# A change to a kernel

A Trainium2 kernel in raw Bass. Each change is traced through the code before it is run; then its result is given, and at the end why.

## The inputs

From the reference program:

~~~python
D_MODEL = 1024
BATCH = 1
SEQ = 256
DEPTH = 2
CTX_LEN = 256
GRID_W = 64
ROPE_BASE = 10000.0
EPS = 1e-6
DA_HEADS = 4
DA_DIM = 64
DA_VDIM = 2 * DA_DIM
Q_BLOCK = 128
SW_HEADS = 8
SW_KV_HEADS = 2
SW_GROUP = SW_HEADS // SW_KV_HEADS
SW_DIM = 64
WINDOW = 128
RT_HEADS = 4
RT_KDIM = 64
RT_VDIM = 128
RT_CHUNK = 128
BRANCH_W = 512
N_BRANCH = 3
SPLIT_SIZES = (
    DA_HEADS * 2 * DA_DIM, DA_HEADS * 2 * DA_DIM, DA_HEADS * DA_VDIM,
    SW_HEADS * SW_DIM, SW_KV_HEADS * SW_DIM, SW_KV_HEADS * SW_DIM,
    RT_HEADS * RT_KDIM, RT_HEADS * RT_KDIM, RT_HEADS * RT_VDIM,
    RT_HEADS * RT_VDIM,
    N_BRANCH * D_MODEL,
)
D_IN = sum(SPLIT_SIZES)
N_EXPERTS = 16
N_GROUPS = 4
EXPERTS_PER_GROUP = N_EXPERTS // N_GROUPS
TOP_K = 2
D_EXPERT = 512
kernel_name = "hybrid_diffusion_trunk_diffattn_swa_retnet_groupmoe"
_drawn_inputs = setup_inputs
def setup_inputs(seed: int = 0) -> dict:
    key = jax.random.key(seed)
    ks = jax.random.split(key, 24)
    nrm = lambda k, shape, s: jax.random.normal(k, shape, jnp.float32) * s
    L, D, E, F = DEPTH, D_MODEL, N_EXPERTS, D_EXPERT
    gamma_logit = jnp.log(2.0 ** (5.0 + jnp.arange(RT_HEADS, dtype=jnp.float32)) - 1.0)
    return {
        "x": nrm(ks[0], (BATCH, SEQ, D), 1.0),
        "c": nrm(ks[1], (BATCH, D), 1.0),
        "ctx": nrm(ks[2], (BATCH, CTX_LEN, D), 1.0),
        "c_ctx": nrm(ks[3], (D,), 1.0),
        "w_ada": nrm(ks[4], (L, D, 6 * D), 0.5 * D ** -0.5),
        "b_ada": nrm(ks[5], (L, 6 * D), 0.01),
        "norm_mix_g": 1.0 + nrm(ks[6], (L, D), 0.05),
        "norm_ffn_g": 1.0 + nrm(ks[7], (L, D), 0.05),
        "w_in": nrm(ks[8], (L, D, D_IN), D ** -0.5),
        "diff_lambda": nrm(ks[9], (L, 4, DA_DIM), 0.1),
        "diff_subln_g": 1.0 + nrm(ks[10], (L, DA_VDIM), 0.05),
        "swa_sink": nrm(ks[11], (L, SW_HEADS), 0.5),
        "ret_decay": gamma_logit + nrm(ks[12], (L, 2, RT_HEADS), 0.1),
        "ret_gn_g": 1.0 + nrm(ks[13], (L, RT_HEADS * RT_VDIM), 0.05),
        "w_branch": nrm(ks[14], (L, N_BRANCH, BRANCH_W, D), BRANCH_W ** -0.5),
        "w_out": nrm(ks[15], (L, D, D), D ** -0.5),
        "router_w": nrm(ks[16], (D, E), D ** -0.5),
        "router_b": nrm(ks[17], (E,), 0.01),
        "w_exp_gate": nrm(ks[18], (L, E, D, F), D ** -0.5),
        "w_exp_up": nrm(ks[19], (L, E, D, F), D ** -0.5),
        "w_exp_down": nrm(ks[20], (L, E, F, D), F ** -0.5),
        "final_g": 1.0 + nrm(ks[21], (D,), 0.05),
    }
def setup_inputs(seed=0):
    import zlib
    import numpy as np
    out = dict(_drawn_inputs(seed))
    spreads = {}
    factors = {'swa_sink': 8.0}
    for name, (base, spread) in spreads.items():
        noise = np.random.default_rng([zlib.crc32(name.encode()), seed]).standard_normal(out[name].shape)
        drawn = base * np.exp(spread * noise) if base else spread * noise
        out[name] = jnp.asarray(drawn.astype(out[name].dtype))
    for name, factor in factors.items():
        out[name] = (out[name] * factor).astype(out[name].dtype)
    return out
~~~

## The kernel

This version passes the check below. Parts that the changes do not touch are left out, as marked.

~~~python
import math
from contextlib import ExitStack
import numpy as np
import concourse.bass as bass
from concourse import mybir
ALU = mybir.AluOpType
ACT = mybir.ActivationFunctionType
AX = mybir.AxisListType
F32 = mybir.dt.float32
BF16 = mybir.dt.bfloat16
I32 = mybir.dt.int32
P = 128
D = 1024
KD = D // P
SEQ = 256
CTX = 256
TOK = CTX + SEQ
NT = TOK // P
XT = CTX // P
DEPTH = 2
GRID_W = 64
EPS = 1e-6
HD = 64
SCALE = HD ** -0.5
DA_H, SW_H, SW_KV, RT_H = 4, 8, 2, 4
WINDOW = P
BW = 512
KB = BW // P
# ... lines 29 to 32 left out
COLS = 256
# ... lines 34 to 38 left out
MODS = 6 * KD
# ... lines 40 to 46 stand in the diff
TAB = 384
def shape_constants():
# ... lines 49 to 51 left out
    rows, cols = (t // GRID_W).astype(np.float32), (t % GRID_W).astype(np.float32)
# ... lines 53 to 75 left out
    return c, r.reshape(P, 8 * TAB)
# ... lines 77 to 83 stand in the diff
    at = 0
# ... lines 85 to 90 left out
        last[s] = key
# ... lines 92 to 95 left out
        ada = iter(range(DIRECT if l == 0 else 0, ADA_TILES))
# ... lines 97 to 101 left out
        ada = iter(range(ADA_TILES))
# ... lines 103 to 117 left out
        at = 2 * first
# ... lines 119 to 123 left out
        self.engine, self.sem, self.n = engine, sem, 0
# ... lines 125 to 128 left out
class Moe:
    def __init__(self, sem, name):
# ... lines 131 to 135 left out
        self.silu = sem(name + "_silu_ready")
# ... lines 137 to 143 left out
        self.rows = sem(name + "_rows_in")
        self.y = sem(name + "_y_out")
def trunk(nc, x, c, ctx, c_ctx, w_ada, b_ada, norm_mix_g, norm_ffn_g, w_in, diff_lambda, diff_subln_g,
          swa_sink, ret_decay, ret_gn_g, w_branch, w_out, router_w, router_b, w_exp_gate, w_exp_up,
# ... lines 148 to 154 stand in the diff
    gate_v = w_exp_gate.rearrange("l e (k p) c -> l e p k c", p=P)
    up_v = w_exp_up.rearrange("l e (k p) c -> l e p k c", p=P)
    down_v = w_exp_down.rearrange("l e (k p) c -> l e p k c", p=P)
# ... lines 158 to 164 stand in the diff
        def sb(name, cols, dt=F32):
            return stack.enter_context(nc.sbuf_tensor(name, [P, cols], dt))
        def sem(name):
            return stack.enter_context(nc.semaphore(name))
        res = sb("residual", NT * D)[:, :].rearrange("p (t d) -> p t d", t=NT)
        hT = sb("hT", KD * TOK)[:, :].rearrange("p (k t) -> p k t", k=KD)
# ... lines 171 to 181 stand in the diff
        lgwork = sb("lgwork", 4 * DEPTH * 2 * RT_H)[:, :].rearrange("p (a n) -> p a n", a=4)
        rw = sb("rw", KD * EXPERTS)[:, :].rearrange("p (k e) -> p k e", e=EXPERTS)
# ... lines 184 to 198 left out
        tri_ones = sb("tri_ones", 2 * P, BF16)
# ... lines 200 to 208 left out
        arena = sb("arena", ARENA)
        def region(at, n):
            assert at + n <= ARENA
            return arena[:, at:at + n]
        def chunks(at, k, n=TOK):
            return region(at, k * n).rearrange("p (k t) -> p k t", k=k)
# ... lines 215 to 224 left out
        yT = chunks(2048, KD)
# ... lines 226 to 241 stand in the diff
        ffn_row = chunks(18944, 4, D)
# ... lines 243 to 246 left out
        mix_tmp = region(16896, D)
# ... lines 248 to 275 stand in the diff
        xn_turned, h_act, h_dve = sem("xn_turned"), sem("h_kept_act"), sem("h_kept_dve")
# ... lines 277 to 281 left out
        o_ready, o_kept = sem("o_ready"), sem("o_kept")
# ... lines 283 to 293 left out
        picked = [sem(f"results_of_tile{i}_in") for i in range(NT)]
        x_done, f_ready, out_done = sem("x_done"), sem("final_ready"), sem("out_done")
        y_scaled = sem("y_scaled")
        moe = Moe(sem, "moe")
# ... lines 298 to 304 stand in the diff
        rows_of = [1 if first_tile(l) else 2 for l in range(DEPTH)]
        def before(counts, l):
            return sum(counts[:l])
        def projections(l):
            lo = first_tile(l) * P
# ... lines 310 to 329 left out
            rows(CG, cg, BW, first_tile(l), "silu")
            return out
        jobs = [projections(l) for l in range(DEPTH)]
        n_act = [sum(j[6] != "dve" for j in js) for js in jobs]
        n_dve = [sum(j[6] == "dve" for j in js) for js in jobs]
        n_rope = [sum(j[6] in ("rope", "bk") for j in js) for js in jobs]
# ... lines 336 to 352 left out
        n_units = [len(u) for u in units]
# ... lines 354 to 361 left out
        def slot(n):
            s = slots[n][0]
            return ring[:, s * TILE:(s + 1) * TILE]
        def kview(n):
            return slot(n).rearrange("p (k c) -> p k c", k=KD)
        def wide(n):
            return slot(n)[:, 0:KB * COLS].rearrange("p (k c) -> p k c", k=KB)
        def expert_slot(s, k):
# ... lines 370 to 385 stand in the diff
                return (gate_ready if kind == "gate" else br_ready,
# ... lines 387 to 396 left out
        def _(sp):
# ... lines 398 to 404 stand in the diff
                    return in_v[l, :, :, GATES + COLS * j:GATES + COLS * (j + 1)]
                if kind == "branch":
                    return branch_v[l, j // 4, j % 4]
                return out_v[l, j]
            def load(n):
# ... lines 410 to 434 stand in the diff
                    mod_row(l, cnd, 4, ffn_row[:, cnd, :], ffn_in)
# ... lines 436 to 440 left out
                def first_expert(j):
                    for half in range(2):
                        sp.wait_ge(*multiplied(in_slot_before(l, 2 * ws[j] + half)))
# ... lines 444 to 489 left out
            sp.dma_start(fg_row, final_g.partition_broadcast(P)).then_inc(fg_in, 16)
            for t in range(XT, NT):
                sp.wait_ge(f_ready, t - XT + 1)
                sp.dma_start(out[0, P * (t - XT):P * (t - XT + 1), :], h_tok[:, t, :]).then_inc(out_done, 16)
            sp.wait_ge(out_done, 16 * (NT - XT))
        @block.tensor
        def _(pe):
            def product(dst, pairs):
                last = None
                for i, (a, b) in enumerate(pairs):
# ... lines 500 to 530 stand in the diff
            for l in range(DEPTH):
                t0 = first_tile(l)
                lo = t0 * P
                for u in range(NORM):
# ... lines 535 to 540 stand in the diff
                    for i in range(2):
                        last = pe.transpose(ps[:, u % 4, P * i:P * (i + 1)],
                                            xn[:, 2 * cnd + i, P * k:P * (k + 1)], ident)
# ... lines 544 to 549 stand in the diff
                for i, (wt, form, at, width, dst, tok, keep) in enumerate(jobs[l]):
# ... lines 551 to 563 left out
                    def rotate(i, raw):
                        pe.wait_ge(*kept_by(l, i))
                        if rope >= 2:
                            pe.wait_ge(rope_done, rope - 1)
# ... lines 568 to 572 left out
                    pending = (i, dst) if keep in ("rope", "bk") else None
                    if i + 1 == len(jobs[l]) or jobs[l][i + 1][0] != wt:
                        if l == 0:
# ... lines 576 to 583 stand in the diff
                    g = base + i
# ... lines 585 to 628 left out
                def outputs(i):
# ... lines 630 to 655 left out
                    last.then_inc(o_ready, 1)
                pe.wait_ge(proj_act, before(n_act, l + 1))
                pe.wait_ge(proj_dve, before(n_dve, l + 1))
# ... lines 659 to 665 stand in the diff
# ... lines 666 to 671 left out
                pe.wait_ge(o_kept, base + n_units[l])
                for b_n, b in enumerate(BRANCH_ORDER):
                    if b != 1:
                        pe.wait_ge(fin_done, 2 * l + b_n)
# ... lines 676 to 683 left out
                    for m in range(KD):
# ... lines 685 to 696 left out
                        if m == 0:
                            pe.wait_ge(oT_ready, 12 * l + 4 * b_n + 4)
                        if v >= 2:
                            pe.wait_ge(y_acc, v - 1)
                        wb = wide(branch_n)
# ... lines 702 to 709 stand in the diff
# ... lines 710 to 717 left out
                def router(t):
                    pe.wait_ge(h2_act, before(nq, l) + t - t0 + 1)
# ... lines 720 to 724 left out
                for t in range(t0, NT):
# ... lines 726 to 736 left out
                    if t > t0:
# ... lines 738 to 745 stand in the diff
# ... lines 746 to 754 left out
# ... lines 755 to 762 stand in the diff
# ... lines 763 to 806 left out
                with pe.If(largest > CAP):
# ... lines 808 to 811 left out
                    with pe.Fori(0, EXPERTS) as e:
                        with pe.Fori(1, ROUNDS) as r:
# ... lines 814 to 819 left out
# ... lines 820 to 855 stand in the diff
                for t in range(of, to):
# ... lines 857 to 866 left out
            def tile_done(l, i):
                act.wait_ge(x_done, before(nq, l) + i + 1)
            for l in range(DEPTH):
# ... lines 870 to 873 left out
                for cnd in range(2):
                    squares(ready, junk, XT * cnd, XT * (cnd + 1))
# ... lines 876 to 881 stand in the diff
                    act.wait_ge(xn_turned, NORM * l + u + 1)
                    act.activation(hT[:, k, 2 * P * cnd:2 * P * (cnd + 1)], ps[:, u % 4, 0:2 * P], ACT.Identity,
# ... lines 884 to 889 stand in the diff
                def powers(h):
                    if h == 0:
                        act.wait_ge(ret_in, 16 * (l + 1))
# ... lines 893 to 899 left out
# ... lines 900 to 905 stand in the diff
                    if keep == "silu":
# ... lines 907 to 914 stand in the diff
# ... lines 915 to 919 left out
                    if i >= 2 and units[l][i - 2][0] == "c":
                        act.wait_ge(o_ready, g - 1)
# ... lines 922 to 928 left out
                def keep_turned(i):
# ... lines 930 to 935 left out
                    act.activation(probT[:, 0:n], ps[:, 4, 0:n], ACT.Copy).then_inc(pt_act, 1)
# ... lines 937 to 939 left out
                for i in range(n_units[l]):
                    if i + 1 < n_units[l]:
# ... lines 942 to 947 stand in the diff
                        act.activation(r[:, t0:NT, :], a[:, t0:NT, :], ACT.Sqrt, bias=eps[:, :], scale=1.0 / P)\
                           .then_inc(fin_std, 1)
                for b_n, b in enumerate(BRANCH_ORDER):
                    for j in range(KB):
                        act.wait_ge(o_turned, 12 * l + 4 * b_n + j + 1)
                        src = ps[:, 4 + j % 2, P * t0:TOK]
                        dst = oT[b][:, j, P * t0:TOK]
                        if b == 1:
                            ins = act.activation(dst, src, ACT.Copy)
# ... lines 957 to 972 left out
                def keep_h2(t):
                    act.wait_ge(h2_turned, 2 * (before(nq, l) + t - t0) + 2)
                    act.activation(hT[:, 4:8, P * t:P * (t + 1)],
                                   ps[:, (2 * (t - t0) + 1) % 4, :].rearrange("p (k t) -> p k t", k=4),
                                   ACT.Copy).then_inc(h2_act, 1)
# ... lines 978 to 982 left out
# ... lines 983 to 990 stand in the diff
                                   ACT.Copy).then_inc(m.rowsT_act, 1)
                def expert(m, k, next_rows, y_before):
                    act.wait_ge(m.gate, k)
                    act.activation(silu_e[0:CAP, :], ps[0:CAP, 0, :], ACT.Silu).then_inc(m.silu, 1)
# ... lines 995 to 1024 left out
        def _(dve):
            step = Steps(dve, dve_step)
# ... lines 1027 to 1035 stand in the diff
                step(dve.tensor_tensor(lt, lv[:, :, 0, :], lv[:, :, 1, :], ALU.mult))
# ... lines 1037 to 1053 left out
                step(dve.scalar_tensor_tensor(out=acc, in0=acc, scalar=1.0, in1=s_, op0=ALU.add, op1=ALU.mult))
# ... lines 1055 to 1116 stand in the diff
                    dve.wait_ge(xn_turned, NORM * l + u + 1)
# ... lines 1118 to 1128 left out
                def roped(dst, is_bk, n):
# ... lines 1130 to 1134 left out
                    if is_bk:
                        dve.wait_ge(rope_done, n + 1)
                        for kv in range(SW_KV):
                            for half in range(2):
# ... lines 1139 to 1145 stand in the diff
                        out_ap = dst[:, tok] if form == "T" else dst[:, tok, 0:width]
# ... lines 1147 to 1151 left out
                    pending = (dst, keep == "bk") if keep in ("rope", "bk") else None
                    tile_ends = i + 1 == len(jobs[l]) or jobs[l][i + 1][0] != wt
# ... lines 1154 to 1165 stand in the diff
                    g = base + i
# ... lines 1167 to 1170 left out
                    if kind == "c":
                        if i >= 2:
                            dve.wait_ge(o_ready, g - 1)
# ... lines 1174 to 1279 left out
                for b_n, b in enumerate(BRANCH_ORDER):
                    for m in range(KD):
# ... lines 1282 to 1287 left out
                        else:
                            part = ytmp[:, v % 2, 0:TOK - lo]
                            dve.wait_ge(y_acc, v - 1)
                            step(dve.tensor_tensor(part, sg, br, ALU.mult))
                            dve.tensor_tensor(y, y, part, ALU.add).then_inc(y_acc, 1)
                        if b_n == 0 and m == 1:
# ... lines 1294 to 1301 stand in the diff
                                    ps[:, 2 * (t - t0) % 4, :].rearrange("p (k t) -> p k t", k=4)).then_inc(h2_dve, 1)
                dve.wait_ge(g1_in, 16 * before(rows_of, l + 1))
                for t in range(t0, NT):
                    cnd = int(t >= XT)
# ... lines 1306 to 1362 left out
                    step(dve.tensor_reduce(dest[:, 0:n, j:j + 1], flat(rt_a), AX.X, ALU.add))
# ... lines 1364 to 1373 stand in the diff
                       .then_inc(m.rowsT_dve, 1)
                def expert(m, k, next_rows, y_before):
                    dve.wait_ge(m.silu, k)
# ... lines 1377 to 1420 left out
            for t in range(XT, NT):
                dve.wait_ge(std_ready, roots(DEPTH, t - XT + 1))
                step(dve.reciprocal(rstd[:, t:t + 1], rstd[:, t:t + 1]))
                dve.scalar_tensor_tensor(out=h_tok[:, t, :], in0=res[:, t, :], scalar=rstd[:, t:t + 1],
# ... lines 1425 to 1430 stand in the diff
            pool.dma_start(list_d.rearrange("(p n) o -> p (n o)", p=P), zero_i[:, :]).then_inc(zeroed, 16)
            pool.wait_ge(ids_ready, 1)
            pool.wait_ge(zeroed, 16)
            def gather(m, k, rows):
                pool.dma_start(idx_i[0:CAP, :], rows, allow_slow_non_contiguous=True).then_inc(m.idx, 16)
                pool.wait_ge(m.idx, k * 16)
                pool.sem_inc(pool_step, 1)
                pool.indirect_dma_start(out=rows_e[0:CAP, :], out_offset=None, in_=h_d,
                                        in_offset=bass.IndirectOffsetOnAxis(ap=idx_i[0:CAP, 0:1], axis=0))\
                    .then_inc(m.rows, 16)
            def pick(l, results):
                for i in range(nq[l]):
                    for j in range(2):
                        pool.indirect_dma_start(out=y_tok[:, i, j, :], out_offset=None, in_=results,
                                                in_offset=bass.IndirectOffsetOnAxis(
# ... lines 1446 to 1476 left out
    shape = (P, n, width)
# ... lines 1478 to 1501 left out
~~~

## The check

Each version is built for the chip and then run in the instruction-level simulator with its race detector on. The run must end, and the outputs must be finite and agree with the reference within bounds. A version can fail by a data race, a semaphore race, a deadlock, NaN or inf, wrong values, a read of memory that it has not written, or a refusal by the build. The simulator fills memory that was never written with NaN and refuses most reads of bytes that still belong to an earlier tile. The race detector takes semaphore waits and drains, with what follows from them, as order. Queue order serves between TensorE's matmuls and transposes, except in the row-tile case below; on another engine it does not order a compute instruction's write after an earlier compute instruction's read, whatever the distance. It also counts as data races, when nothing orders them, two engines on one PSUM bank and 32-partition quadrant, reads included; two matmuls from different row tiles of one tiling mode into one bank and quadrant; and two Pool instructions in which different Q7 cores both read or both write the same 16 partitions, the cores being counted from each operand's start partition. A wait on an engine's compute instruction covers its earlier compute instructions. Most reads of SBUF or PSUM bytes last written under another tensor's name are refused, padding included.

## Change 1, to the kernel above

~~~diff
--- before.py
+++ after.py
@@ -40,7 +40,9 @@
 AQ, AK, AV, BQ, BK, BV, CQ, CK, CV, CG, GATES = (int(v) for v in np.cumsum(
     [0, 512, 512, 512, 512, 128, 128, 256, 256, 512, 512]))
 W_IN_TILES = GATES // COLS
-ADA_TILES = MODS * P // COLS
+ADA_GROUPS = 3
+ADA_TILES = ADA_GROUPS * KD
+ADA_W = MODS * P // ADA_GROUPS
 DIRECT = 8
 C_ID, C_COS, C_SIN, C_PERM, C_TRI, C_ONE, C_MUP, C_MLO, C_E, C_PRI, C_END = (int(v) for v in np.cumsum(
     [0, P, SEQ, SEQ, P, P, P, P, P, EXPERTS, EXPERTS]))
@@ -77,7 +79,7 @@
 def first_tile(l):
     return 0 if l < DEPTH - 1 else XT
 def ada_after(j):
-    return min(DIRECT + max(j + 1, 0) + min(j + 1, 2), ADA_TILES)
+    return min(DIRECT + 2 * max(j, 0), ADA_TILES)
 def weight_tiles():
     order, slots, expert_slots = [], [], []
     last, fills = [None] * RING, [0] * RING
@@ -148,7 +150,7 @@
           w_exp_down, final_g, consts, ret_consts, out):
     order, slots, expert_slots = weight_tiles()
     place = {key: n for n, key in enumerate(order)}
-    ada_v = w_ada.rearrange("l (k p) (j c) -> l j p k c", p=P, c=COLS)
+    ada_v = w_ada.rearrange("l (k p) (g c) -> l g k p c", p=P, g=ADA_GROUPS)
     in_v = w_in.rearrange("l (k p) c -> l p k c", p=P)
     branch_v = w_branch.rearrange("l b (k p) (h c) -> l b h p k c", p=P, c=COLS)
     out_v = w_out.rearrange("l (k p) (h c) -> l h p k c", p=P, c=COLS)
@@ -158,7 +160,7 @@
     list_d = nc.dram_tensor("slot_tokens", (TOK * EXPERTS, 1), I32, kind="Internal").ap()
     h_d = nc.dram_tensor("moe_rows", (TOK, D), F32, kind="Internal").ap()
     y_d = nc.dram_tensor("moe_results", (TOK * EXPERTS, D), F32, kind="Internal").ap()
-    mod_d = nc.dram_tensor("mod_rows", (DEPTH, 2 * MODS, P), F32, kind="Internal").ap()
+    mod_d = nc.dram_tensor("mod_rows", (DEPTH, 2, 2 * ADA_W), F32, kind="Internal").ap()
     list_v = list_d.rearrange("(q e) o -> e q o", e=EXPERTS)
     y_v = y_d.rearrange("(q e) d -> e q d", e=EXPERTS)
     with ExitStack() as stack:
@@ -171,11 +173,11 @@
         ring = sb("ring", RING * TILE)
         cst = sb("cst", C_END)
         ret_tab = sb("ret_tab", RT_H * 2 * TAB)[:, :].rearrange("p (h j u) -> p h j u", h=RT_H, j=2)
-        mods = sb("mods", DEPTH * 2 * MODS)[:, :].rearrange("p (l c m) -> p l c m", l=DEPTH, c=2)
-        b_col = sb("b_col", DEPTH * MODS)
-        NCOL = 2 * KD + 4 * KD + DEPTH + DEPTH * KB
+        mods = sb("mods", DEPTH * 2 * 2 * KD)[:, :].rearrange("p (l c m) -> p l c m", l=DEPTH, c=2)
+        gain = sb("gain", DEPTH * 512)[:, :].rearrange("p (l n) -> p l n", l=DEPTH)
+        NCOL = DEPTH + DEPTH * KB
         p_col = sb("p_col", NCOL)
-        condT = sb("condT", KD * 2)[:, :].rearrange("p (k c) -> p k c", c=2)
+        cond = sb("cond", KD * 32)[:, :].rearrange("p (k c) -> p k c", c=32)
         sink = sb("sink", DEPTH * SW_H)
         rbias = sb("rbias", EXPERTS)
         loggam = sb("loggam", DEPTH * 2 * RT_H)
@@ -226,16 +228,18 @@
         sig = chunks(15872, 2, TOK)
         ytmp = chunks(16896, 2)
         xn = chunks(18944, NT, D)
-        junk = region(14336, 512).bitcast(BF16)
+        junk = region(6144, 512).bitcast(BF16)
         ret_c = region(15872, 8 * TAB).rearrange("p (a u) -> p a u", a=4)
         ret_t = chunks(23040, 2, 2 * TAB)
         lam_in = region(0, DEPTH * 4 * HD)
         lam_t = region(512, DEPTH * 2 * HD)
         rows_in = chunks(1024, 2, P)
-        ada_sums = [(chunks(20480, 2, COLS), chunks(24576, 2, COLS)), (chunks(8192, 2, COLS), chunks(18432, 2, COLS))]
-        ada_early = chunks(2048, 2, COLS)
-        def ada_sum(l, j):
-            return ada_early if (l, j) in ((0, 3), (0, 7)) else ada_sums[l][j % 2]
+        bias_at = ((2048, 13824, 14336), (8192, 8704, 9216))
+        mod_at = ((24576, 14848, 15360), (9728, 10240, 10752))
+        def bias_rows(l, g, n=1):
+            return chunks(bias_at[l][g], n, 512)
+        def mod_rows(l, g, n=1):
+            return chunks(mod_at[l][g], n, 512)
         scoreT = region(3072, TOK)
         g_row = chunks(23040, 2, D)
         fg_row = region(18944, D)
@@ -248,28 +252,27 @@
         fin_tmp = region(17920, BW)
         y_tok = region(3072, 2 * NT * D).rearrange("p (t c d) -> p t c d", t=NT, c=2)
         silu_e, hid_e, hidT_e = region(14336, FE), region(14848, FE), chunks(15360, KF, P)
-        mod_sb = sb('mod_sb', P)
         ident = cst[:, C_ID:C_ID + P]
         cosT, sinT = cst[:, C_COS:C_COS + SEQ], cst[:, C_SIN:C_SIN + SEQ]
         perm, ones = cst[:, C_PERM:C_PERM + P], cst[:, C_ONE:C_ONE + P]
         below, every = tri_ones[:, 0:P], tri_ones[:, P:2 * P]
         m_up, m_lo = cst[:, C_MUP:C_MUP + P], cst[:, C_MLO:C_MLO + P]
         e_num, pri = cst[:, C_E:C_E + EXPERTS], cst[:, C_PRI:C_PRI + EXPERTS]
-        PARAMS = 12
-        PC_MIX, PC_FFN = 2 * KD, 2 * KD + DEPTH * KD
-        PC_SUB, PC_GN = 2 * KD + 2 * DEPTH * KD, 2 * KD + 2 * DEPTH * KD + DEPTH
+        PARAMS = 7
+        PC_SUB, PC_GN = 0, DEPTH
         ps = stack.enter_context(nc.psum_tensor("ps", [P, 8, 512], F32))
         param_in, x_in, const_in, ret_in = sem("param_in"), sem("x_in"), sem("const_in"), sem("ret_in")
         slot_in = [sem(f"slot{s}_in") for s in range(RING)]
         expert_in = [sem(f"expert_{name}_in") for name in ("gate", "up", "down")]
-        ada_parts = sem("ada_parts")
         ada_ready = sem("ada_ready")
+        ident_in, cond_in, bias_in = sem("ident_in"), sem("cond_in"), [sem(f"bias{n}_in") for n in range(3)]
+        rows_zeroed, mods_row = sem("rows_zeroed"), sem("mods_row_ready")
         eps_set = sem("eps_set")
         cols_turned, cols_kept = sem("cols_turned"), sem("cols_kept")
         cond_ready, lam_ready = sem("cond_ready"), sem("lam_ready")
         lam_exp, gam_ready = sem("lam_exp"), sem("gam_ready")
-        mods_a, mods_b = sem("mods_a_ready"), sem("mods_b_ready")
-        mods_turned, mods_kept, mods_out = sem("mods_turned"), sem("mods_kept"), sem("mods_out")
+        mods_a = sem("mods_a_ready")
+        mods_turned, mods_out = sem("mods_turned"), sem("mods_out")
         ret_pow, ret_done = sem("ret_pow"), sem("ret_done")
         sq_ready, std_ready, xn_ready = sem("sq_ready"), sem("std_ready"), sem("xn_ready")
         rstd_ready = sem("rstd_ready")
@@ -298,7 +301,7 @@
         more = [Moe(sem, f"more{l}") for l in range(DEPTH)]
         more_w = [[sem(f"more{l}_slot{s}_in") for s in range(3)] for l in range(DEPTH)]
         more_go = [sem(f"more{l}_go") for l in range(DEPTH)]
-        dve_step, pool_step, ada_step = sem("dve_step"), sem("pool_step"), sem("ada_step")
+        dve_step, pool_step = sem("dve_step"), sem("pool_step")
         nq = [NT - first_tile(l) for l in range(DEPTH)]
         def roots(l, n):
             return sum(2 + q for q in nq[:l]) + n
@@ -370,16 +373,12 @@
             return ring[:, 2 * s * TILE:2 * (s + 1) * TILE].rearrange("p (k c) -> p k c", k=k)
         def arrived(eng, n):
             return eng.wait_ge(slot_in[slots[n][0]], 16 * slots[n][1])
-        def direct(l, j):
-            return l == 0 and j < DIRECT and j % 2 == 0
-        def in_parts(l, j):
-            return sum(not direct(m, i) for m in range(l + 1) for i in range(ADA_TILES) if (m, i) <= (l, j))
         GB = 3 * KD
         NORM = 2 * KD
         def multiplied(key):
             kind, l, j = key
             if kind == "ada":
-                return (ada_ready, ADA_TILES * l + j + 1) if direct(l, j) else (ada_parts, in_parts(l, j))
+                return ada_ready, ADA_TILES * l + j + 1
             if kind == "in":
                 return proj_ready, before(n_jobs, l) + sum(job[0] <= j for job in jobs[l])
             if kind in ("gate", "branch"):
@@ -398,7 +397,7 @@
             def source(key):
                 kind, l, j = key
                 if kind == "ada":
-                    return ada_v[l, j]
+                    return ada_v[l, j // KD, j % KD]
                 if kind == "in":
                     return in_v[l, :, :, COLS * j:COLS * (j + 1)]
                 if kind == "gate":
@@ -410,25 +409,23 @@
                 s, _, last = slots[n]
                 if last is not None:
                     sp.wait_ge(*multiplied(last))
-                sp.dma_start(wide(n) if order[n][0] == "branch" else kview(n), source(order[n]))\
+                to = {"branch": wide, "ada": slot}.get(order[n][0], kview)
+                sp.dma_start(to(n), source(order[n]))\
                   .then_inc(slot_in[s], 16)
             def expert_tile(l, e, j, s, arrival):
                 sp.dma_start(expert_slot(s, KF if j == 2 else KD), (gate_v, up_v, down_v)[j][l, e])\
                   .then_inc(arrival, 16)
             def mod_row(l, cond, m, dst, done):
-                src = mod_d[l, cond * MODS + m * KD:cond * MODS + (m + 1) * KD, :].rearrange("k c -> (k c)")
-                sp.dma_start(dst, src.partition_broadcast(P)).then_inc(done, 16)
+                sp.dma_start(dst, mod_d[l, cond, D * (m - 2):D * (m - 1)].partition_broadcast(P)).then_inc(done, 16)
             n = 0
             for l in range(DEPTH):
                 t0 = first_tile(l)
                 conds = (0, 1) if t0 == 0 else (1,)
                 while order[n] != ("out", l, 0):
-                    if n == 2:
-                        sp.wait_ge(param_in, 16 * PARAMS)
                     load(n)
                     n += 1
                 sp.wait_ge(oT_ready, 12 * (l + 1))
-                sp.wait_ge(mods_out, 16 * (l + 1))
+                sp.wait_ge(mods_out, 32 * (l + 1))
                 for cnd in conds:
                     mod_row(l, cnd, 2, g_row[:, cnd, :], g1_in)
                 for cnd in conds:
@@ -500,31 +497,23 @@
                     last = pe.matmul(dst, a, b, start=(i == 0), stop=(i == len(pairs) - 1))
                 return last
             def ada_tile(l, j):
-                if direct(l, j):
-                    n = place[("ada", l, j)]
-                    arrived(pe, n)
-                    w = kview(n)
-                    for i in range(COLS // P):
-                        m = COLS // P * j + i
-                        last = product(ps[:, 7, 2 * m:2 * m + 2],
-                                       [(w[:, k, P * i:P * (i + 1)], condT[:, k, :]) for k in range(KD)])
-                else:
-                    pe.wait_ge(ada_parts, in_parts(l, j))
-                    for i in range(COLS // P):
-                        for cnd in range(2):
-                            at = 2 * (COLS // P * j + i) + cnd
-                            last = pe.matmul(ps[:, 7, at:at + 2], ada_sum(l, j)[:, cnd, P * i:P * (i + 1)], ones[:, 0:2],
-                                             start=True, stop=True)
+                g, k = divmod(j, KD)
+                n = place[("ada", l, j)]
+                if k == 0 and ADA_GROUPS * l + g > 0:
+                    pe.wait_ge(mods_row, ADA_GROUPS * l + g)
+                arrived(pe, n)
+                for c in range(4):
+                    last = pe.matmul(ps[32 * c:32 * (c + 1), 7, :], cond[:, k, :], slot(n)[:, 512 * c:512 * (c + 1)],
+                                     start=(k == 0), stop=(k == KD - 1))
                 last.then_inc(ada_ready, 1)
             def mods_turn(l):
-                pe.wait_ge(mods_b, l + 1)
-                pe.transpose(ps[0:2 * MODS, 6, 0:P], mods[:, l, :, :].rearrange("p c m -> p (c m)"), ident)\
-                  .then_inc(mods_turned, 1)
-            pe.wait_ge(const_in, 16)
-            pe.wait_ge(param_in, 16 * PARAMS)
-            pe.transpose(ps[:, 0, 0:DEPTH * MODS], rows_in[0:DEPTH * MODS, 0, :], ident[0:DEPTH * MODS, 0:DEPTH * MODS])\
-              .then_inc(cols_turned, 1)
-            pe.transpose(ps[:, 1, 0:NCOL], rows_in[0:NCOL, 1, :], ident[0:NCOL, 0:NCOL]).then_inc(cols_turned, 1)
+                pe.wait_ge(mods_row, ADA_GROUPS * l + 1)
+                for q in range(4):
+                    last = pe.transpose(ps[:, 6, P * q:P * (q + 1)], mod_rows(l, 0)[:, 0, P * q:P * (q + 1)], ident)
+                last.then_inc(mods_turned, 1)
+            pe.wait_ge(ident_in, 16)
+            pe.wait_ge(cond_in, 32)
+            pe.transpose(ps[:, 0, 0:2 * KD], rows_in[0:2 * KD, 0, :], ident[0:2 * KD, 0:2 * KD]).then_inc(cols_turned, 1)
             pe.wait_ge(cond_ready, 1)
             for j in range(DIRECT):
                 ada_tile(0, j)
@@ -535,6 +524,8 @@
                     cnd, k = divmod(u, KD)
                     if k == 0:
                         pe.wait_ge(xn_ready, NT * l + 2 * cnd + 2)
+                    if u == 4 and l == 0:
+                        mods_turn(0)
                     if u >= 4:
                         v = NORM * l + u - 4
                         pe.wait_ge(h_act if v % 2 else h_dve, v // 2 + 1)
@@ -544,6 +535,9 @@
                     last.then_inc(xn_turned, 1)
                 pe.wait_ge(h_act, KD * (l + 1))
                 pe.wait_ge(h_dve, KD * (l + 1))
+                if l == 0:
+                    pe.wait_ge(param_in, 16 * PARAMS)
+                    pe.transpose(ps[:, 6, 0:NCOL], rows_in[0:NCOL, 1, :], ident[0:NCOL, 0:NCOL]).then_inc(cols_turned, 1)
                 rope = before(n_rope, l)
                 pending = None
                 ada = DIRECT
@@ -576,8 +570,6 @@
                             while ada < ada_after(wt - 1):
                                 ada_tile(0, ada)
                                 ada += 1
-                if l == 0:
-                    mods_turn(0)
                 base = before(n_units, l)
                 def scores(i):
                     kind, h, t = units[l][i]
@@ -659,7 +651,8 @@
                 pe.wait_ge(rope_done, before(n_rope, l + 1))
                 pe.wait_ge(bk_done, l + 1)
                 if l == 0:
-                    pe.wait_ge(mods_kept, 1)
+                    pe.wait_ge(mods_row, ADA_GROUPS)
+                    pe.wait_ge(cols_kept, 1)
                 scores(0)
                 scores(1)
                 for i in range(n_units[l]):
@@ -702,8 +695,14 @@
                         last = product(ps[:, 2 + v % 2, lo:TOK],
                                        [(wb[:, k, P * (m % 2):P * (m % 2 + 1)], oT[b][:, k, lo:TOK]) for k in range(KB)])
                         last.then_inc(br_ready, 1)
-                        if l + 1 < DEPTH and KD * b_n + m:
-                            ada_tile(l + 1, KD * b_n + m - 1)
+                        if l + 1 < DEPTH:
+                            j = KD * b_n + m - 1
+                            if j == KD + 2:
+                                mods_turn(l + 1)
+                            if j >= 0:
+                                ada_tile(l + 1, j)
+                            if j == ADA_TILES - 2:
+                                ada_tile(l + 1, j + 1)
                 def turn_h2(t):
                     pe.wait_ge(h2_ready, before(nq, l) + t - t0 + 1)
                     for half in range(2):
@@ -738,8 +737,6 @@
                         turn_h2(t - 1)
                     if t > t0 + 1:
                         router(t - 2)
-                if l + 1 < DEPTH:
-                    ada_tile(l + 1, ADA_TILES - 1)
                 router(NT - 2)
                 turn_h2(NT - 1)
                 router(NT - 1)
@@ -755,8 +752,9 @@
                 product(ps[:, 5, 64:64 + EXPERTS], [(every, assign[:, s, :]) for s in range(nq[l])])\
                     .then_inc(placed, 1)
                 pe.wait_ge(count_ready, l + 1)
-                if l == 0:
-                    mods_turn(1)
+                if l + 1 < DEPTH:
+                    pe.wait_ge(mods_row, ADA_GROUPS * (l + 2))
+                    pe.wait_ge(mods_a, l + 2)
                 def turn_rows(m, k):
                     pe.wait_ge(m.rows, k * 16)
                     for j in range(KD):
@@ -820,36 +818,47 @@
                             pe.wait_ge(m.y_dve, k)
                             pe.nop().then_inc(more_go[l], 1)
                 pe.nop()
-        def keep_mods(act, l):
-            act.wait_ge(mods_turned, l + 1)
-            act.activation(mod_sb[0:2 * MODS, :], ps[0:2 * MODS, 6, 0:P], ACT.Copy).then_inc(mods_kept, 1)
-            act.wait_ge(mods_kept, l + 1)
-            act.dma_start(mod_d[l], mod_sb[0:2 * MODS, :]).then_inc(mods_out, 16)
+        def quarters(rows, cnd):
+            return rows[cnd:P:32]
+        def store_mods(act, l):
+            act.wait_ge(mods_row, ADA_GROUPS * (l + 1))
+            for cnd in range(2):
+                act.dma_start(mod_d[l, cnd, :].rearrange("(g c n) -> c g n", g=2, c=4),
+                              quarters(mod_rows(l, 1, 2), cnd)).then_inc(mods_out, 16)
+        def load_bias(act, l, g, n, done):
+            for cnd in range(2):
+                act.dma_start(quarters(bias_rows(l, g, n), cnd),
+                              b_ada[l, ADA_W * g:ADA_W * (g + n)].rearrange("(g c n) -> c g n", g=n, c=4)).then_inc(done, 16)
         @block.scalar
         def _(act):
-            act.dma_start(cst[:, :], consts).then_inc(const_in, 16)
-            act.dma_start(rows_in[0:DEPTH * MODS, 0, :], b_ada.rearrange("l (m c) -> (l m) c", c=P)).then_inc(param_in, 16)
-            at = 0
-            for src in (c.rearrange("b (k c) -> (b k) c", c=P), c_ctx.rearrange("(k c) -> k c", c=P),
-                        norm_mix_g.rearrange("l (k c) -> (l k) c", c=P), norm_ffn_g.rearrange("l (k c) -> (l k) c", c=P),
-                        diff_subln_g, ret_gn_g.rearrange("l (k c) -> (l k) c", c=P)):
-                act.dma_start(rows_in[at:at + src.shape[0], 1, :], src).then_inc(param_in, 16)
-                at += src.shape[0]
-            for dst, src in ((sink[:, :], swa_sink.rearrange("l h -> (l h)")), (rbias[:, :], router_b),
-                             (loggam[:, :], ret_decay.rearrange("l f h -> (l f h)")),
-                             (lam_in, diff_lambda.rearrange("l a d -> (l a d)"))):
-                act.dma_start(dst, src.partition_broadcast(P)).then_inc(param_in, 16)
-            act.dma_start(rw, router_w.rearrange("(k p) e -> p k e", p=P)).then_inc(param_in, 16)
-            act.wait_ge(cols_turned, 2)
-            act.activation(b_col[:, :], ps[:, 0, 0:DEPTH * MODS], ACT.Copy).then_inc(cols_kept, 1)
-            for cnd, at in ((0, KD), (1, 0)):
-                ins = act.activation(condT[:, :, cnd], ps[:, 1, at:at + KD], ACT.Silu)
-                if cnd == 1:
-                    ins.then_inc(cond_ready, 1)
-            act.activation(p_col[:, :], ps[:, 1, 0:NCOL], ACT.Copy).then_inc(cols_kept, 1)
+            act.dma_start(rows_in[0:KD, 0, :], c_ctx.rearrange("(k c) -> k c", c=P)).then_inc(cond_in, 16)
+            act.dma_start(rows_in[KD:2 * KD, 0, :], c.rearrange("b (k c) -> (b k) c", c=P)).then_inc(cond_in, 16)
+            act.dma_start(cst[:, 0:P], consts[:, 0:P]).then_inc(ident_in, 16)
             act.dma_start(res[:, 0:XT, :], ctx.rearrange("b (t p) d -> p (b t) d", p=P)).then_inc(x_in, 16)
             act.dma_start(res[:, XT:NT, :], x.rearrange("b (t p) d -> p (b t) d", p=P)).then_inc(x_in, 16)
-            act.dma_start(ret_c, ret_consts.rearrange("p (a u) -> p a u", a=4)).then_inc(ret_in, 16)
+            act.wait_ge(rows_zeroed, 4)
+            load_bias(act, 0, 0, 1, bias_in[0])
+            for cnd in range(2):
+                for at, src in ((0, norm_ffn_g), (P // 2, norm_mix_g)):
+                    act.dma_start(gain[at + cnd:at + P // 2:32],
+                                  src.rearrange("l (c n) -> c l n", c=2)).then_inc(bias_in[0], 16)
+            act.wait_ge(cols_turned, 1)
+            for cnd, at in ((1, 0), (0, KD)):
+                ins = act.activation(cond[:, :, 1 - cnd], ps[:, 0, at:at + KD], ACT.Silu)
+            ins.then_inc(cond_ready, 1)
+            def late_params():
+                act.dma_start(cst[:, P:C_END], consts[:, P:C_END]).then_inc(const_in, 16)
+                at = 0
+                for src in (diff_subln_g, ret_gn_g.rearrange("l (k c) -> (l k) c", c=P)):
+                    act.dma_start(rows_in[at:at + src.shape[0], 1, :], src).then_inc(param_in, 16)
+                    at += src.shape[0]
+                for dst, src in ((sink[:, :], swa_sink.rearrange("l h -> (l h)")), (rbias[:, :], router_b),
+                                 (loggam[:, :], ret_decay.rearrange("l f h -> (l f h)")),
+                                 (lam_in, diff_lambda.rearrange("l a d -> (l a d)"))):
+                    act.dma_start(dst, src.partition_broadcast(P)).then_inc(param_in, 16)
+                act.dma_start(rw, router_w.rearrange("(k p) e -> p k e", p=P)).then_inc(param_in, 16)
+                load_bias(act, 0, 1, 2, bias_in[1])
+                act.dma_start(ret_c, ret_consts.rearrange("p (a u) -> p a u", a=4)).then_inc(ret_in, 16)
             sq = 0
             def squares(ready, junk_at, of, to=NT):
                 nonlocal sq
@@ -876,6 +885,8 @@
                     act.wait_ge(rstd_ready, 2 * l + cnd + 1)
                     for t in range(XT * cnd, XT * (cnd + 1)):
                         act.activation(xn[:, t, :], res[:, t, :], ACT.Copy, scale=rstd[:, t:t + 1]).then_inc(xn_ready, 1)
+                if l == 0:
+                    late_params()
                 act.wait_ge(mods_a, l + 1)
                 for u in range(1, NORM, 2):
                     cnd, k = divmod(u, KD)
@@ -884,6 +895,8 @@
                                    bias=mods[:, l, cnd, k:k + 1], scale=mods[:, l, cnd, KD + k:KD + k + 1])\
                        .then_inc(h_act, 1)
                 if l == 0:
+                    act.wait_ge(cols_turned, 2)
+                    act.activation(p_col[:, :], ps[:, 6, 0:NCOL], ACT.Copy).then_inc(cols_kept, 1)
                     act.wait_ge(lam_ready, 1)
                     act.activation(lam[:, 4:8], lam[:, 0:4], ACT.Exp).then_inc(lam_exp, 1)
                     act.activation(lgwork[:, 1, :], lgwork[:, 0, :], ACT.Exp).then_inc(lam_exp, 1)
@@ -900,6 +913,10 @@
                 for i, (wt, form, at, width, dst, tok, keep) in enumerate(jobs[l]):
                     if 1 <= wt <= RT_H and jobs[l][i - 1][0] != wt:
                         powers(wt - 1)
+                    if (l, wt) == (0, W_IN_TILES - 3) and jobs[l][i - 1][0] != wt:
+                        store_mods(act, 0)
+                    if (l, keep) == (0, "silu") and jobs[l][i - 1][6] != "silu":
+                        act.wait_ge(mods_out, 32)
                     if keep == "dve":
                         continue
                     act.wait_ge(proj_ready, before(n_jobs, l) + i + 1)
@@ -907,8 +924,6 @@
                         act.activation(dst[:, tok, :], ps[:, i % 4, 0:width], ACT.Silu).then_inc(proj_act, 1)
                     else:
                         act.activation(dst[:, tok], ps[:, i % 4, 0:tok.stop - tok.start], ACT.Copy).then_inc(proj_act, 1)
-                if l == 0:
-                    keep_mods(act, 0)
                 base = before(n_units, l)
                 def exps(i):
                     kind, h, t = units[l][i]
@@ -942,6 +957,9 @@
                         keep_turned(i + 1)
                     if i + 2 < n_units[l]:
                         exps(i + 2)
+                if l + 1 < DEPTH:
+                    act.wait_ge(o_ready, base + n_units[l])
+                    load_bias(act, l + 1, 0, 3, bias_in[2])
                 def branch_roots():
                     act.wait_ge(fin_sq, 2 * (l + 1))
                     for a, r in ((ssc, rsc), (ssh, rsh)):
@@ -983,8 +1001,8 @@
                 act.wait_ge(logits, before(nq, l + 1))
                 act.activation(scoreT[0:EXPERTS, 0:P * nq[l]], ps[0:EXPERTS, 6, 0:P * nq[l]], ACT.Sigmoid)\
                    .then_inc(scored, 1)
-                if l == 0:
-                    keep_mods(act, 1)
+                if l + 1 < DEPTH:
+                    store_mods(act, l + 1)
                 def keep_rows(m, k):
                     act.wait_ge(m.rowsT, k)
                     act.activation(rowsT_e[:, 0:4, 0:CAP], ps[:, 2, :].rearrange("p (k t) -> p k t", k=4)[:, :, 0:CAP],
@@ -1027,9 +1045,9 @@
             def bc(ap, *shape):
                 return ap.broadcast_to(shape)
             dve.memset(eps[:, :], EPS).then_inc(eps_set, 1)
-            dve.wait_ge(const_in, 16)
-            dve.tensor_copy(tri_ones[:, :], cst[:, C_TRI:C_TRI + 2 * P])
             def mixers_constants():
+                dve.wait_ge(const_in, 16)
+                dve.tensor_copy(tri_ones[:, :], cst[:, C_TRI:C_TRI + 2 * P])
                 dve.wait_ge(param_in, 16 * PARAMS)
                 lv = lam_in.rearrange("p (n a d) -> p n a d", a=2, d=HD)
                 lt = lam_t.rearrange("p (n d) -> p n d", d=HD)
@@ -1055,62 +1073,42 @@
                 step(dve.tensor_scalar(acc, acc, 2.0, None, ALU.mult))
                 dve.scalar_tensor_tensor(out=loggam[:, :], in0=loggam[:, :], scalar=0.0, in1=acc,
                                          op0=ALU.min, op1=ALU.subtract).then_inc(gam_ready, 1)
-                dve.wait_ge(cols_kept, 2)
+                dve.wait_ge(cols_kept, 1)
                 for l in range(DEPTH):
                     init = 0.8 - 0.6 * math.exp(-0.3 * l)
                     step(dve.tensor_scalar(p_col[:, PC_SUB + l:PC_SUB + l + 1], p_col[:, PC_SUB + l:PC_SUB + l + 1],
                                            1.0 - init, None, ALU.mult))
-            def modulation(l, lo, hi, scale_at, gain_at, done):
-                m = mods[:, l, :, lo:hi]
-                src = ps[:, 7, 0:2 * MODS].rearrange("p (m c) -> p c m", c=2)[:, :, lo:hi]
-                b = b_col[:, MODS * l + lo:MODS * l + hi].unsqueeze(1)
-                step(dve.tensor_tensor(m, src, bc(b, P, 2, hi - lo), ALU.add))
-                m = mods[:, l, :, scale_at:scale_at + KD]
-                g = p_col[:, gain_at + KD * l:gain_at + KD * (l + 1)].unsqueeze(1)
-                dve.scalar_tensor_tensor(out=m, in0=m, scalar=1.0, in1=bc(g, P, 2, KD), op0=ALU.add, op1=ALU.mult)\
-                   .then_inc(done, 1)
+            def modulation(l, g):
+                if l:
+                    dve.wait_ge(bias_in[2], 32)
+                else:
+                    dve.wait_ge(bias_in[min(g, 1)], 32 if g else 96)
+                dve.wait_ge(ada_ready, ADA_TILES * l + KD * (g + 1))
+                row = mod_rows(l, g)[:, 0, :]
+                ins = dve.tensor_tensor(row, ps[:, 7, :], bias_rows(l, g)[:, 0, :], ALU.add)
+                if g != 1:
+                    step(ins)
+                    part = slice(P // 2, P) if g == 0 else slice(0, P // 2)
+                    ins = dve.scalar_tensor_tensor(out=row[part, :], in0=row[part, :], scalar=1.0, in1=gain[part, l, :],
+                                                   op0=ALU.add, op1=ALU.mult)
+                ins.then_inc(mods_row, 1)
+            def keep_mods(l):
+                dve.wait_ge(mods_turned, l + 1)
+                dve.tensor_copy(mods[:, l, :, :].rearrange("p r (c q) -> p r c q", c=4),
+                                ps[:, 6, :].rearrange("p (q c r) -> p r c q", q=4, c=4)[:, 0:2, :, :]).then_inc(mods_a, 1)
             def inverse_roots(l, cnd):
                 dve.wait_ge(std_ready, roots(l, cnd + 1))
                 part = rstd[:, XT * cnd:XT * (cnd + 1)]
                 dve.reciprocal(part, part).then_inc(rstd_ready, 1)
-            ada_steps = 0
-            def ada_tile(l, j):
-                nonlocal ada_steps
-                if direct(l, j):
-                    return
-                n = place[("ada", l, j)]
-                arrived(dve, n)
-                last = j - 4 if l == 0 and j < DIRECT else j - 2
-                if last >= 0:
-                    dve.wait_ge(ada_ready, ADA_TILES * l + last + 1)
-                for k in range(KD):
-                    for cnd in range(2):
-                        acc, w, by = ada_sum(l, j)[:, cnd, :], kview(n)[:, k, :], condT[:, k, cnd:cnd + 1]
-                        if k == 0:
-                            ins = dve.tensor_scalar(acc, w, by, None, ALU.mult)
-                        else:
-                            dve.wait_ge(ada_step, ada_steps - 1)
-                            ins = dve.scalar_tensor_tensor(out=acc, in0=w, scalar=by, in1=acc, op0=ALU.mult, op1=ALU.add)
-                        if (k, cnd) == (KD - 1, 1):
-                            ins.then_inc(ada_parts, 1)
-                        else:
-                            ins.then_inc(ada_step, 1)
-                            ada_steps += 1
             for l in range(DEPTH):
                 t0 = first_tile(l)
                 lo = P * t0
                 if l == 0:
-                    dve.wait_ge(cond_ready, 1)
-                    for j in range(DIRECT // 2):
-                        ada_tile(0, j)
-                if l == 0:
                     inverse_roots(0, 0)
                 inverse_roots(l, 1)
                 if l == 0:
-                    for j in range(DIRECT // 2, DIRECT):
-                        ada_tile(0, j)
-                    dve.wait_ge(ada_ready, DIRECT)
-                    modulation(0, 0, 2 * KD, KD, PC_MIX, mods_a)
+                    modulation(0, 0)
+                    keep_mods(0)
                 dve.wait_ge(mods_a, l + 1)
                 for u in range(0, NORM, 2):
                     cnd, k = divmod(u, KD)
@@ -1139,7 +1137,7 @@
                                 ins = dve.tensor_copy(bkT[HD * half:HD * (half + 1), kv, :],
                                                       dst[HD * kv:HD * (kv + 1), :])
                                 step(ins) if (kv, half) != (1, 1) else ins.then_inc(bk_done, 1)
-                rope, pending, ada = before(n_rope, l), None, DIRECT
+                rope, pending = before(n_rope, l), None
                 for i, (wt, form, at, width, dst, tok, keep) in enumerate(jobs[l]):
                     if keep == "dve":
                         dve.wait_ge(proj_ready, before(n_jobs, l) + i + 1)
@@ -1154,12 +1152,9 @@
                     if tile_ends and 1 <= wt <= RT_H:
                         table(wt - 1)
                     if l == 0 and tile_ends:
-                        while ada < ada_after(wt):
-                            ada_tile(0, ada)
-                            ada += 1
-                if l == 0:
-                    dve.wait_ge(ada_ready, ADA_TILES)
-                    modulation(0, 2 * KD, MODS, 4 * KD, PC_FFN, mods_b)
+                        for g in range(1, ADA_GROUPS):
+                            if ada_after(wt - 2) < KD * (g + 1) <= ada_after(wt - 1):
+                                modulation(0, g)
                 base = before(n_units, l)
                 def maxima(i):
                     kind, h, t = units[l][i]
@@ -1294,8 +1289,12 @@
                             finish(2)
                         if b_n == 0 and m == 3:
                             finish(0)
-                        if l + 1 < DEPTH:
-                            ada_tile(l + 1, KD * b_n + m)
+                        if l + 1 < DEPTH and m == 1 and b_n > 0:
+                            modulation(l + 1, b_n - 1)
+                        if l + 1 < DEPTH and (b_n, m) == (1, 4):
+                            keep_mods(l + 1)
+                if l + 1 < DEPTH:
+                    modulation(l + 1, ADA_GROUPS - 1)
                 def keep_h2(t):
                     dve.wait_ge(h2_turned, 2 * (before(nq, l) + t - t0) + 1)
                     dve.tensor_copy(hT[:, 0:4, P * t:P * (t + 1)],
@@ -1364,10 +1363,6 @@
                 dve.tensor_copy(dest_i[:, 0:2 * n], dest[:, 0:n, :].rearrange("p t j -> p (t j)")).then_inc(dest_ready, 1)
                 step(dve.tensor_reduce(top[:, 0, 0:1], ps[:, 5, 64:64 + EXPERTS], AX.X, ALU.max))
                 dve.tensor_copy(count_i[:, :], top[:, 0, 0:1]).then_inc(count_ready, 1)
-                if l + 1 < DEPTH:
-                    dve.wait_ge(ada_ready, ADA_TILES * (l + 2))
-                    modulation(l + 1, 0, 2 * KD, KD, PC_MIX, mods_a)
-                    modulation(l + 1, 2 * KD, MODS, 4 * KD, PC_FFN, mods_b)
                 def keep_rows(m, k):
                     dve.wait_ge(m.rowsT, k)
                     dve.tensor_copy(rowsT_e[:, 4:8, 0:CAP], ps[:, 3, :].rearrange("p (k t) -> p k t", k=4)[:, :, 0:CAP])\
@@ -1425,6 +1420,10 @@
                                          in1=fg_row, op0=ALU.mult, op1=ALU.mult).then_inc(f_ready, 1)
         @block.gpsimd
         def _(pool):
+            pool.memset(cond[:, :, :], 0).then_inc(rows_zeroed, 1)
+            pool.memset(bias_rows(0, 0)[:, 0, :], 0).then_inc(rows_zeroed, 1)
+            pool.memset(gain[:, :, :], 0).then_inc(rows_zeroed, 1)
+            pool.memset(bias_rows(0, 1, 2), 0).then_inc(rows_zeroed, 1)
             pool.memset(zero_i[:, :], 0).then_inc(zero_ready, 1)
             pool.iota(tok_i[:, :], pattern=[[P, NT]], base=0, channel_multiplier=1).then_inc(ids_ready, 1)
             pool.wait_ge(zero_ready, 1)
~~~

### Trace

1. Hunks in order.
 - Constants: `ADA_GROUPS = 3`, 24 ada tiles per layer; new `ada_after`; `ada_v` regrouped; `mod_d` becomes (2, 2, 4096).
 - SBUF: `mods` shrinks, `gain` and `cond` (32 columns per k) are new, `b_col`, `condT` and `mod_sb` go.
 - Arena: `junk` moves from 14336 to 6144; `bias_at` and `mod_at` replace the ada sums.
 - Semaphores: `ident_in`, `cond_in`, `bias_in`, `rows_zeroed`, `mods_row`; `PARAMS = 7`.
 - SP: ada tiles are loaded flat; `mods_out` counts 32 per layer.
 - PE: `ada_tile` into four column tiles of bank 7; `mods_turn` into bank 6; parameters transposed into bank 6; the `const_in` wait goes.
 - ACT: `store_mods`, `load_bias`, `late_params`.
 - DVE: `modulation(l, g)`, `keep_mods`; the partial products go.
 - Pool: four memsets.

2. Does the ada layout give the same numbers? Group g covers 2048 columns, in four quarters of 512 on partitions 32c and 32c+1. For g=0, quarters 2 and 3 are the mixer scale, on partitions 64 to 127. `part = slice(P // 2, P)` meets `gain` from `(P // 2, norm_mix_g)`. For g=2, quarters 0 and 1 are the FFN scale and meet `norm_ffn_g` at rows 0 to 63. Groups 1 and 2 store modulations 2 to 5, and `mod_row` reads `D * (m - 2)`. `cond` column 0 comes from `c_ctx` and column 1 from `c`, as `cnd` requires. The values agree.

3. Are zero rows clean in layer 0? `cond`, the bias rows and `gain` are zeroed by Pool, ACT waits `rows_zeroed, 4` before the bias DMAs, and DVE waits `bias_in[0], 96`: two bias DMAs and four gain DMAs give 6×16 = 96. Groups 1 and 2 wait 32. In layer 1 the unused bias rows hold older arena data; the transposed columns read are only r = 0 and 1. Who last wrote 8192 to 9728 stands in left-out lines.

4. Is accumulation in bank 7 legal? Each of the four matmuls writes one 32-partition quadrant with `start=(k == 0)`. The Trainium skill's PSUM page makes the zero region bank times quadrant, so the four groups do not clear one another. They all use the full row range, so they are not different row tiles. Before a new group `pe.wait_ge(mods_row, ADA_GROUPS * l + g)` puts the DVE read first.

5. Does the ada schedule deadlock? `GATES` is 3840, so there are 15 input tiles. `ada_after(4)` = 16, so PE completes tiles 14 and 15 at wt = 5, and DVE calls `modulation(0, 1)` there, as 14 < 16 <= 16. PE starts tile 16 at wt = 6. Group 2 ends at wt = 9 by the same condition. In layer 1, tile 7 comes at b_n = 1, m = 0, DVE modulates at m = 1, and tile 8 follows PE's m = 1 products, which DVE needs first. The transpose comes at j = 10, m = 3, and `keep_mods` at m = 4. Tiles 22 and 23 come at the last m, then DVE runs the last group. No cycle.

6. PE drops `const_in`; is `perm` ordered? DVE's `mixers_constants` waits `const_in`, then `lam_ready` follows; ACT waits `lam_ready` before its layer 0 projections, and PE's `rotate` waits `kept_by`. The printed names give a chain, the body of `kept_by` being left out. The seven parameter DMAs are 2 + 4 + 1. PE waits for them before the second transpose.

7. What shares the new `junk`? `region(6144, 512)` covers 6144 to 6656. `y_tok = region(3072, 2 * NT * D)` covers 3072 to 11264. Tile i, result j starts at 3072 + 2048i + 1024j, so tile 1, result 1 is 6144 to 7168. `junk` lies inside it. The old `junk` at 14336 lay outside `y_tok`, over `silu_e`, which the experts have finished with by then.

8. When is `junk` written? `squares(ready, junk, XT * cnd, XT * (cnd + 1))` runs at the start of each layer, on ACT, for tiles 0 and 1 first. In layer 0 nothing is in `y_tok` yet, so that pass is quiet. In layer 1 the tile gate is the question. `tile_done(l, i)` is `act.wait_ge(x_done, before(nq, l) + i + 1)`, a per-tile count, and the picked results have a semaphore per tile, `results_of_tile{i}_in`. The lines that define `ready` are left out. With the per-tile gate, layer 1's square of tile 0 starts at `x_done` = 1.

9. Follow that case. At `x_done` = 1, DVE has added tile 0's results. DVE's read of `y_tok[:, 1, 1, :]` for tile 1 may still be pending. ACT then writes 512 words at 6144. No wait printed on ACT covers `x_done` = 2 at that time. That is a write on ACT against a DVE read of the same bytes, on different queues. Moving the address brought in no wait.

10. Could a later wait close it? The wait for tile 1 comes after the write for tile 0. `mods_a` and `rstd_ready` come after the squares. `mods_out` and `store_mods(1)` come before the results are picked. A left-out wait on ACT for `x_done` = 2 before this write would close it; the printed helper takes a tile index and does not suggest that.

11. Remaining places: bank 6 holds the transposed modulations, the parameters and later outputs; PE waits `cols_kept, 1` before `scores(0)`, and PE goes through `h_dve` before the parameter transpose, after DVE's `keep_mods(0)`. `store_mods(act, 0)` is followed by `mods_out, 32` before the silu jobs overwrite. These close.

12. Forecast: the overlap of `junk` with tile 1's second result is certain by address; its lack of order rests on the per-tile gate. That is met in layer 1 as an unordered write, so a data race is reported ahead of any wrong value. The other arena places rest on left-out lines and are ranked below.

Verdict before the run: it fails with a data race (chance of passing: 25 in 100).

### Result

The version failed with a data race.

~~~text
RaceCondition: Single-core race (core 0)
WRITE(arena) without proper synchronization with prior op READ(arena) that updates mods_out to 48, but this WRITE only waited on mods_out >= 32. Both are SDMA packets (numbered per (queue, engine) ring, over the whole run, in the order their producers registered them): prior is packets on HWDGE queue of Activation (qActDynamicHW) engines 0,1,2,3 (#26 on engine 0); current is packets on SWDGE queue 0 (qPoolDynamic) engines 0,1,2,3,4,5,6,7,8,9,10,11,12,13,14,15 (#48 on engine 0): different DMA queues, and nothing but a waited semaphore orders packets across queues. Remedy: wait the earlier DMA's [cut]
Prior Instruction I-4999 : ACT DMACopy wait:S[mods_row_ready]>=6 out=[dt.float32@mod_rows_set+8192:[[512, 4], [2048, 2], [1, 512]]] in=[dt.float32@arena_set+10240:[[802816, 4], [512, 2], [1, 512]]] queue=qActDynamicHW mode=Copy oob_is_err=True cce_op=AluOpType.bypass single_packet=False ant_dge_precooked=False  update:S[mods_out]+=16
Current Instruction I-7857 :  PL DMACopy out=[dt.float32@arena_set+10240:[[25088, 128], [1, 1024]]] in=[dt.float32@moe_results_set:[[1024, 2048], [1, 1024]], dt.int32@dest_i_set+7:[[8, 128], [1, 1]], R[Pool_last_index_7855]] queue=qPoolDynamic mode=Copy oob_is_err=True cce_op=AluOpType.bypass single_packet=False ant_dge_precooked=False  update:S[results_of_tile3_in]+=16
~~~

## Trying a fix

The message names the ACT copy out of arena 10240, which raises `mods_out` to 48, and Pool's gather into 10240, which raises `results_of_tile3_in` and has waited only for 32. `mod_at[1]` puts groups 1 and 2 at 10240 to 11264, and `store_mods(1)` reads them by DMA. Tile 3, result 1 of `y_tok` starts at 3072 + 2048*3 + 1024 = 10240. Issuing the copies before the experts does not complete them; layer 0 brings `mods_out` to 32 and layer 1's two copies bring it to 64. The new `mod_at` set this off. Pool must wait for 64 before layer 0's gathers; only there does the overwriting begin. The same slip, an address inside `y_tok` without a wait, likely affects `junk`, as step 9 found: only layer 0's first squares need 6144.

~~~diff
--- before.py
+++ after.py
@@ -229,5 +229,6 @@
         ytmp = chunks(16896, 2)
         xn = chunks(18944, NT, D)
-        junk = region(6144, 512).bitcast(BF16)
+        junk = region(14336, 512).bitcast(BF16)
+        first_junk = region(6144, 512).bitcast(BF16)
         ret_c = region(15872, 8 * TAB).rearrange("p (a u) -> p a u", a=4)
         ret_t = chunks(23040, 2, 2 * TAB)
@@ -882,5 +883,5 @@
                         tile_done(l - 1, t - first_tile(l - 1))
                 for cnd in range(2):
-                    squares(ready, junk, XT * cnd, XT * (cnd + 1))
+                    squares(ready, junk if l else first_junk, XT * cnd, XT * (cnd + 1))
                     act.wait_ge(rstd_ready, 2 * l + cnd + 1)
                     for t in range(XT * cnd, XT * (cnd + 1)):
@@ -1439,4 +1440,6 @@
                     .then_inc(m.rows, 16)
             def pick(l, results):
+                if l + 1 < DEPTH:
+                    pool.wait_ge(mods_out, 32 * (l + 2))
                 for i in range(nq[l]):
                     for j in range(2):
~~~

A wait for 64 covers both copies of layer 1's rows, so every gather of layer 0 follows their reads. ACT issues them before its expert work and they need nothing from the gathers, so no cycle arises. `junk` regains its passing address outside `y_tok`, while layer 0's first squares stay clear of the bias rows at 14336. Left-out users of the moved arena rows remain the risk, above all in layer 1, which the failed run did not reach. Chance of passing: 82 in 100.

The patched version passed the check.

The run confirms that waiting for 64 orders both layer 1 stores before layer 0's gathers; it was made in the simulator, not on a chip. That wait cures the reported fault. It stands before every gather of layer 0, though of the blocks of `y_tok` only tile 3's result 1, at 10240 to 11264, covers the rows that the store reads. The `junk` hunk takes back the change's move to 6144 for every later use. It follows step 9's reading of `ready`, whose definition is left out. The patch's context line `tile_done(l - 1, t - first_tile(l - 1))` supports a wait per tile, but no run tested the hunk alone.

## Why change 1 failed

The rule that decides the case is on the Trainium skill's DMA page: across queues, a waited completion semaphore, at its full count, orders DMAs, and the order in which they are issued does not. Before the change the stored rows lay in `mod_sb`, a tensor of its own, so no gather into `y_tok` could reach the bytes that the store was reading, and `pick` needed no wait for `mods_out`. A chip has the same hazard: expert results could be stored as layer 1's modulations, though the expert work in between makes it rare (not run).

The trace in hindsight. The outcome was reached by a wrong cause: steps 7 to 10 and 12 blame `junk`, while the message names `store_mods` against `pick`. Step 10 is false: "`mods_out` and `store_mods(1)` come before the results are picked". Only the issue on ACT comes earlier; completion was not waited for. Step 7 had `y_tok` at 3072 to 11264 but never tested `mod_at`'s 9728 to 11264 against it. Step 12's "The other arena places rest on left-out lines" is false too: `mod_at`, `store_mods`, `y_tok` and the indirect DMA of `pick` are all printed. Step 11 closed the layer 0 store correctly. Step 9's race rests on a wait per tile in `ready`, of which only the patch's context shows a line; its overlap at 6144 is real, and the patched version has `junk` at 14336, outside `y_tok`, after layer 0's first squares. Whether it raced was not run.

To carry over. When a change moves a DMA's source from a tensor of its own into a shared arena, check every later region over those addresses, and that each write there from another queue or by any engine's compute, the issuing engine's included, is ordered after that DMA's full completion count, by a wait of its own or through a chain of waits.
